# Order of the expert weight loads on the sync queue: gate and up chunks issued one expert ahead of the down chunks

A Trainium2 kernel in raw Bass, reviewed for correctness before it was run.

## The reference

~~~python
import math
import jax, jax.numpy as jnp
from jax import lax
import numpy as np
D_MODEL = 2048
BATCH = 1
SEQ = 256
DEPTH = 1
DEC_BATCH = 8
DEC_SEQ = 1
PAST_LEN = 2048
PAGE_SIZE = 128
S5_WIDTH = D_MODEL // 2
S5_GROUP = 16
S5_GROUPS = S5_WIDTH // S5_GROUP
S5_STATE = 64
HG_WIDTH = D_MODEL // 2
HG_HEAD_DIM = 128
HG_HEADS = HG_WIDTH // HG_HEAD_DIM
HG_CHUNK = 64
SPLIT_SIZES = (S5_WIDTH, HG_WIDTH, HG_WIDTH, HG_WIDTH, HG_WIDTH, D_MODEL, D_MODEL)
IN_COLS = sum(SPLIT_SIZES)
SPLIT_POINTS = tuple(np.cumsum(SPLIT_SIZES)[:-1].tolist())
N_GROUPS = 4
EXPERTS_PER_GROUP = 8
N_EXPERTS = N_GROUPS * EXPERTS_PER_GROUP
TOP_K = 2
D_EXPERT = 256
PLE_DIM = 256
DEEPNORM_ALPHA = (2 * DEPTH) ** 0.25
DEEPNORM_BETA = (8 * DEPTH) ** -0.25
LN_EPS = 1e-5
RMS_EPS = 1e-6
DT_MIN = 1e-3
DT_MAX = 1e-1
kernel_name = "s5_hgrn2_gated_parallel_hiermoe_decoder_step"
F32 = jnp.float32
def layer_norm(x, gain, bias):
    xf = x.astype(F32)
    mu = jnp.mean(xf, axis=-1, keepdims=True)
    var = jnp.mean(jnp.square(xf - mu), axis=-1, keepdims=True)
    return ((xf - mu) * lax.rsqrt(var + LN_EPS) * gain.astype(F32) + bias.astype(F32)).astype(x.dtype)
def rms_norm(x, gain):
    xf = x.astype(F32)
    return xf * lax.rsqrt(jnp.mean(jnp.square(xf), axis=-1, keepdims=True) + RMS_EPS) * gain.astype(F32)
def s5_mixer(u, s_re, s_im, lam_re, lam_im, log_dt, b_re, b_im, c_re, c_im, d_skip, w_glu):
    bt, t, _ = u.shape
    uf = u.astype(F32)
    dt = jnp.exp(log_dt.astype(F32))[:, None]
    lr = lam_re.astype(F32)
    li = lam_im.astype(F32)
    mag = jnp.exp(lr * dt)
    ab_re = mag * jnp.cos(li * dt)
    ab_im = mag * jnp.sin(li * dt)
    den = lr * lr + li * li
    nr = ab_re - 1.0
    zr = (nr * lr + ab_im * li) / den
    zi = (ab_im * lr - nr * li) / den
    bre = b_re.astype(F32)
    bim = b_im.astype(F32)
    bb_re = zr[..., None] * bre - zi[..., None] * bim
    bb_im = zr[..., None] * bim + zi[..., None] * bre
    ug = uf.reshape(bt, t, S5_GROUPS, S5_GROUP)
    bu_re = jnp.einsum('gnc,btgc->btgn', bb_re, ug)
    bu_im = jnp.einsum('gnc,btgc->btgn', bb_im, ug)
    sr = s_re.astype(F32)
    si = s_im.astype(F32)
    bu_re = bu_re.at[:, 0].add(ab_re * sr - ab_im * si)
    bu_im = bu_im.at[:, 0].add(ab_re * si + ab_im * sr)
    a_re = jnp.broadcast_to(ab_re, bu_re.shape)
    a_im = jnp.broadcast_to(ab_im, bu_im.shape)
    def combine(e1, e2):
        a1r, a1i, b1r, b1i = e1
        a2r, a2i, b2r, b2i = e2
        return (a2r * a1r - a2i * a1i,
                a2r * a1i + a2i * a1r,
                a2r * b1r - a2i * b1i + b2r,
                a2r * b1i + a2i * b1r + b2i)
    _, _, x_re, x_im = lax.associative_scan(combine, (a_re, a_im, bu_re, bu_im), axis=1)
    y = (jnp.einsum('gcn,btgn->btgc', c_re.astype(F32), x_re)
         - jnp.einsum('gcn,btgn->btgc', c_im.astype(F32), x_im))
    y = y.reshape(bt, t, S5_WIDTH) + d_skip.astype(F32) * uf
    y = jax.nn.gelu(y)
    y = y * jax.nn.sigmoid(y @ w_glu.astype(F32))
    return y.astype(u.dtype), x_re[:, -1], x_im[:, -1]
def gated_recurrence_blocks(q, k, v, logf, s0):
    bt, t, h, dk = q.shape
    c = min(HG_CHUNK, t)
    n_blocks = -(-t // c)
    pad = n_blocks * c - t
    if pad:
        pw = ((0, 0), (0, pad), (0, 0), (0, 0))
        q, k, v, logf = [jnp.pad(a, pw) for a in (q, k, v, logf)]
    def to_blocks(a):
        return jnp.moveaxis(a.reshape(bt, n_blocks, c, h, a.shape[-1]), 1, 0)
    causal = jnp.tril(jnp.ones((c, c), dtype=bool))[None, :, :, None, None]
    def step(s, blk):
        qc, kc, vc, gc = blk
        g_cum = jnp.cumsum(gc, axis=1)
        inter = jnp.einsum('bthk,bhkv->bthv', qc * jnp.exp(g_cum), s)
        diff = g_cum[:, :, None] - g_cum[:, None, :]
        decay = jnp.exp(jnp.where(causal, diff, -jnp.inf))
        scores = jnp.einsum('bthk,btshk,bshk->btsh', qc, decay, kc)
        intra = jnp.einsum('btsh,bshv->bthv', scores, vc)
        g_last = g_cum[:, -1]
        k_dec = kc * jnp.exp(g_last[:, None] - g_cum)
        s_new = jnp.exp(g_last)[..., None] * s + jnp.einsum('bshk,bshv->bhkv', k_dec, vc)
        return s_new, inter + intra
    s_fin, o = lax.scan(step, s0, (to_blocks(q), to_blocks(k), to_blocks(v), to_blocks(logf)))
    o = jnp.moveaxis(o, 0, 1).reshape(bt, n_blocks * c, h, v.shape[-1])[:, :t]
    return o, s_fin
def hgrn2_mixer(q_pre, f_pre, i_pre, g_pre, lb, s0, gn_gain):
    bt, t, _ = q_pre.shape
    shp = (bt, t, HG_HEADS, HG_HEAD_DIM)
    q = jax.nn.silu(q_pre.astype(F32)).reshape(shp)
    f = lb + (1.0 - lb) * jax.nn.sigmoid(f_pre.astype(F32))
    logf = jnp.log(f).reshape(shp)
    k = (1.0 - f).reshape(shp)
    v = i_pre.astype(F32).reshape(shp)
    o, s_new = gated_recurrence_blocks(q, k, v, logf, s0.astype(F32))
    o = rms_norm(o, gn_gain) * jax.nn.silu(g_pre.astype(F32).reshape(shp))
    return o.reshape(bt, t, HG_WIDTH).astype(q_pre.dtype), s_new
def hierarchical_moe(h, w_gr, b_gr, w_er, b_er, w_g, w_u, w_d):
    lead = h.shape[:-1]
    tok = h.reshape(-1, D_MODEL)
    grp_logits = (tok @ w_gr).astype(F32) + b_gr.astype(F32)
    grp_prob = jax.nn.softmax(grp_logits, axis=-1)
    grp_p, grp_idx = lax.top_k(grp_prob, 1)
    exp_logits = ((tok @ w_er).astype(F32) + b_er.astype(F32)).reshape(-1, N_GROUPS, EXPERTS_PER_GROUP)
    in_grp = jnp.einsum('mge,mg->me', exp_logits, jax.nn.one_hot(grp_idx[:, 0], N_GROUPS, dtype=F32))
    top_logit, top_local = lax.top_k(in_grp, TOP_K)
    top_w = jax.nn.softmax(top_logit, axis=-1) * grp_p
    top_e = grp_idx * EXPERTS_PER_GROUP + top_local
    combine = jnp.sum(jax.nn.one_hot(top_e, N_EXPERTS, dtype=F32) * top_w[..., None], axis=1)
    hid = jax.nn.silu(jnp.einsum('md,edf->mef', tok, w_g)) * jnp.einsum('md,edf->mef', tok, w_u)
    hid = hid * combine[:, :, None].astype(hid.dtype)
    out = jnp.einsum('mef,efd->md', hid, w_d)
    return out.reshape(*lead, D_MODEL)
def trunk_layer(x, p, s5_re, s5_im, hg_s, lb,
                w_in, lam_re, lam_im, log_dt, b_re, b_im, c_re, c_im, d_skip, w_glu, gn_gain,
                w_ba, w_bb, w_o, ln1_g, ln1_b,
                w_gr, b_gr, w_er, b_er, w_g, w_u, w_d,
                w_pp, w_pg, ln2_g, ln2_b):
    z = x @ w_in
    u_a, q_b, f_b, i_b, g_b, gate_a, gate_b = jnp.split(z, SPLIT_POINTS, axis=-1)
    y_a, s5_re_new, s5_im_new = s5_mixer(u_a, s5_re, s5_im, lam_re, lam_im, log_dt,
                                         b_re, b_im, c_re, c_im, d_skip, w_glu)
    y_b, hg_new = hgrn2_mixer(q_b, f_b, i_b, g_b, lb, hg_s, gn_gain)
    merged = jax.nn.sigmoid(gate_a) * (y_a @ w_ba) + jax.nn.sigmoid(gate_b) * (y_b @ w_bb)
    h = layer_norm(DEEPNORM_ALPHA * x + merged @ w_o, ln1_g, ln1_b)
    moe = hierarchical_moe(h, w_gr, b_gr, w_er, b_er, w_g, w_u, w_d)
    ple = jax.nn.sigmoid(h @ w_pg) * (p @ w_pp)
    x_new = layer_norm(DEEPNORM_ALPHA * h + moe + ple, ln2_g, ln2_b)
    return x_new, s5_re_new, s5_im_new, hg_new
def setup_inputs(seed: int = 0) -> dict:
    key = jax.random.key(seed)
    ks = iter(jax.random.split(key, 48))
    def nrm(shape, scale):
        return scale * jax.random.normal(next(ks), shape, F32)
    lam_im_base = jnp.pi * jnp.arange(S5_STATE, dtype=F32)
    return {
        "x_prompt": nrm((BATCH, SEQ, D_MODEL), 1.0),
        "x_sample": nrm((DEC_BATCH, DEC_SEQ, D_MODEL), 1.0),
        "p_prompt": nrm((DEPTH, BATCH, SEQ, PLE_DIM), 1.0),
        "p_sample": nrm((DEPTH, DEC_BATCH, DEC_SEQ, PLE_DIM), 1.0),
        "state_s5_re": nrm((DEPTH, DEC_BATCH, S5_GROUPS, S5_STATE), 0.5),
        "state_s5_im": nrm((DEPTH, DEC_BATCH, S5_GROUPS, S5_STATE), 0.5),
        "state_hgrn": nrm((DEPTH, DEC_BATCH, HG_HEADS, HG_HEAD_DIM, HG_HEAD_DIM), 0.5),
        "w_in": nrm((DEPTH, D_MODEL, IN_COLS), D_MODEL ** -0.5),
        "s5_lambda_re": -0.5 + nrm((DEPTH, S5_GROUPS, S5_STATE), 0.01),
        "s5_lambda_im": lam_im_base + nrm((DEPTH, S5_GROUPS, S5_STATE), 0.01),
        "s5_log_dt": jax.random.uniform(next(ks), (DEPTH, S5_GROUPS), F32,
                                        minval=math.log(DT_MIN), maxval=math.log(DT_MAX)),
        "s5_b_re": nrm((DEPTH, S5_GROUPS, S5_STATE, S5_GROUP), (2 * S5_GROUP) ** -0.5),
        "s5_b_im": nrm((DEPTH, S5_GROUPS, S5_STATE, S5_GROUP), (2 * S5_GROUP) ** -0.5),
        "s5_c_re": nrm((DEPTH, S5_GROUPS, S5_GROUP, S5_STATE), (2 * S5_STATE) ** -0.5),
        "s5_c_im": nrm((DEPTH, S5_GROUPS, S5_GROUP, S5_STATE), (2 * S5_STATE) ** -0.5),
        "s5_d": nrm((DEPTH, S5_WIDTH), 1.0),
        "s5_w_glu": nrm((DEPTH, S5_WIDTH, S5_WIDTH), S5_WIDTH ** -0.5),
        "hg_lower_bounds": 1.0 + nrm((DEPTH, HG_WIDTH), 0.3),
        "hg_norm_gain": 1.0 + nrm((DEPTH, HG_HEAD_DIM), 0.02),
        "w_branch_a": nrm((DEPTH, S5_WIDTH, D_MODEL), S5_WIDTH ** -0.5),
        "w_branch_b": nrm((DEPTH, HG_WIDTH, D_MODEL), HG_WIDTH ** -0.5),
        "w_out": nrm((DEPTH, D_MODEL, D_MODEL), DEEPNORM_BETA * D_MODEL ** -0.5),
        "ln1_gain": 1.0 + nrm((DEPTH, D_MODEL), 0.02),
        "ln1_bias": nrm((DEPTH, D_MODEL), 0.02),
        "w_group_router": nrm((DEPTH, D_MODEL, N_GROUPS), D_MODEL ** -0.5),
        "b_group_router": nrm((DEPTH, N_GROUPS), 0.01),
        "w_expert_router": nrm((DEPTH, D_MODEL, N_EXPERTS), D_MODEL ** -0.5),
        "b_expert_router": nrm((DEPTH, N_EXPERTS), 0.01),
        "w_exp_gate": nrm((DEPTH, N_EXPERTS, D_MODEL, D_EXPERT), D_MODEL ** -0.5),
        "w_exp_up": nrm((DEPTH, N_EXPERTS, D_MODEL, D_EXPERT), D_MODEL ** -0.5),
        "w_exp_down": nrm((DEPTH, N_EXPERTS, D_EXPERT, D_MODEL), DEEPNORM_BETA * D_EXPERT ** -0.5),
        "w_ple_proj": nrm((DEPTH, PLE_DIM, D_MODEL), DEEPNORM_BETA * PLE_DIM ** -0.5),
        "w_ple_gate": nrm((DEPTH, D_MODEL, D_MODEL), D_MODEL ** -0.5),
        "ln2_gain": 1.0 + nrm((DEPTH, D_MODEL), 0.02),
        "ln2_bias": nrm((DEPTH, D_MODEL), 0.02),
    }
def reference(x_prompt, x_sample, p_prompt, p_sample, state_s5_re, state_s5_im, state_hgrn,
              w_in, s5_lambda_re, s5_lambda_im, s5_log_dt, s5_b_re, s5_b_im, s5_c_re, s5_c_im,
              s5_d, s5_w_glu, hg_lower_bounds, hg_norm_gain, w_branch_a, w_branch_b, w_out,
              ln1_gain, ln1_bias, w_group_router, b_group_router, w_expert_router, b_expert_router,
              w_exp_gate, w_exp_up, w_exp_down, w_ple_proj, w_ple_gate, ln2_gain, ln2_bias):
    lb_soft = jax.nn.softmax(hg_lower_bounds.astype(F32), axis=0)
    lb_all = jnp.cumsum(lb_soft, axis=0) - lb_soft[0]
    bp = x_prompt.shape[0]
    zero_re = jnp.zeros((bp, S5_GROUPS, S5_STATE), F32)
    zero_hg = jnp.zeros((bp, HG_HEADS, HG_HEAD_DIM, HG_HEAD_DIM), F32)
    xp, xs = x_prompt, x_sample
    pr_re, pr_im, pr_hg, sm_re, sm_im, sm_hg = [], [], [], [], [], []
    for i in range(DEPTH):
        layer_w = (w_in[i], s5_lambda_re[i], s5_lambda_im[i], s5_log_dt[i], s5_b_re[i], s5_b_im[i],
                   s5_c_re[i], s5_c_im[i], s5_d[i], s5_w_glu[i], hg_norm_gain[i],
                   w_branch_a[i], w_branch_b[i], w_out[i], ln1_gain[i], ln1_bias[i],
                   w_group_router[i], b_group_router[i], w_expert_router[i], b_expert_router[i],
                   w_exp_gate[i], w_exp_up[i], w_exp_down[i], w_ple_proj[i], w_ple_gate[i],
                   ln2_gain[i], ln2_bias[i])
        xp, a_re, a_im, a_hg = trunk_layer(xp, p_prompt[i], zero_re, zero_re, zero_hg, lb_all[i], *layer_w)
        xs, b_re, b_im, b_hg = trunk_layer(xs, p_sample[i], state_s5_re[i], state_s5_im[i],
                                           state_hgrn[i], lb_all[i], *layer_w)
        pr_re.append(a_re); pr_im.append(a_im); pr_hg.append(a_hg)
        sm_re.append(b_re); sm_im.append(b_im); sm_hg.append(b_hg)
    return (xp, xs,
            jnp.stack(pr_re), jnp.stack(pr_im), jnp.stack(pr_hg),
            jnp.stack(sm_re), jnp.stack(sm_im), jnp.stack(sm_hg))
_drawn_inputs = setup_inputs
def setup_inputs(seed=0):
    import zlib
    import numpy as np
    out = dict(_drawn_inputs(seed))
    spreads = {}
    factors = {'s5_lambda_re': 16.411,
     'hg_norm_gain': 6.066,
     'b_group_router': 17.475,
     'b_expert_router': 6.472,
     'ln2_gain': 8.065,
     'ln2_bias': 8.131}
    for name, (base, spread) in spreads.items():
        noise = np.random.default_rng([zlib.crc32(name.encode()), seed]).standard_normal(out[name].shape)
        drawn = base * np.exp(spread * noise) if base else spread * noise
        out[name] = __import__('jax').numpy.asarray(drawn.astype(out[name].dtype))
    for name, factor in factors.items():
        out[name] = (out[name] * factor).astype(out[name].dtype)
    return out
~~~

## The kernel before

This version passed the check below.

Parts that the change does not touch are left out, as marked.

~~~python
from contextlib import ExitStack
import numpy as np
import concourse.bass as bass
from concourse import mybir
F32 = mybir.dt.float32
F32R = mybir.dt.float32r
I32 = mybir.dt.int32
U32 = mybir.dt.uint32
ALU = mybir.AluOpType
ACT = mybir.ActivationFunctionType
AX_X = mybir.AxisListType.X
P = 128
D = 2048
KD = D // P
T = 256
NB = 8
NT = T + NB
HALF = 128
W = 1024
KW = W // P
NST = 32
HEADS = 8
HG = 4
GROUPS, EPG, FE = 4, 8, 256
SLOTS = 128
ROUNDS = 3
ALPHA = 2.0 ** 0.25
LN_EPS, RMS_EPS = 1e-5, 1e-6
TOK = [(0, 128), (128, 128), (256, 8)]
LEVELS = [1, 2, 4, 8, 16, 32, 64]
C_ID, C_LT, C_IO, C_MJ, C_MC, C_MB, C_CS = 0, 128, 256, 384, 388, 390, 392
C_RS = 408
C_MASK = C_RS + 512
C_END = C_MASK + 8 * 128
# ... lines 35 to 52 left out
RD = 4
RH = 2
BLK_IN, BLK_GLU, BLK_BA, BLK_BB, BLK_O, BLK_PP, BLK_PG = 0, 18, 20, 24, 28, 32, 36
N_IN, N_GLU, N_BA, N_BB, N_O, N_PP, N_PG, N_END = 0, 72, 76, 84, 92, 108, 110, 126
SPLIT_IN = 8
# ... lines 58 to 61 left out
def build(nc, t, outs):
    base = (nc.sbuf_base + 63) // 64 * 64
    end = nc.sbuf_usable_end
    R_CONST = base
    R_XT = R_CONST + 17920
    R_Z = R_XT + KD * NT * 4
    ZSZ = KW * NT * 4
    R_GAB = R_Z + 5 * ZSZ
    R_RAW = R_GAB + 2 * KD * NT * 4
    R_HI = R_RAW + RD * 8192
    R_AR = R_HI + RH * 8192
# ... lines 73 to 108 left out
    XT = at("XT", R_XT, [P, KD, NT])
    U = at("U", R_Z, [P, KW, NT])
    Q = at("Q", R_Z + ZSZ, [P, KW, NT])
    FG = at("FG", R_Z + 2 * ZSZ, [P, KW, NT])
    IV = at("IV", R_Z + 3 * ZSZ, [P, KW, NT])
    G = at("G", R_Z + 4 * ZSZ, [P, KW, NT])
    GA = at("GA", R_GAB, [P, KD, NT])
    GB = at("GB", R_GAB + KD * NT * 4, [P, KD, NT])
    XH = at("XH", R_GAB, [P, KD, NT], F32R)
    XL = at("XL", R_GAB + KD * NT * 4, [P, KD, NT], F32R)
# ... lines 119 to 124 left out
    BBT = at("BBT", R_AR + 32768, [P, 2, KW, 128])
    CT = at("CT", R_AR + 40960, [P, 2, KW, 128])
# ... lines 127 to 150 left out
    PP = at("PP", R_AR, [P, HG, T])
    SS = at("SS", R_AR + 4096, [P, HG, T])
# ... lines 153 to 167 left out
    YGH = at("YGH", R_AR, [P, KW, NT], F32R)
    YGL = at("YGL", R_AR + ZSZ, [P, KW, NT], F32R)
    YAH = at("YAH", R_AR + 2 * ZSZ, [P, KW, NT], F32R)
    YAL = at("YAL", R_AR + 3 * ZSZ, [P, KW, NT], F32R)
    YBH = at("YBH", R_AR + 4 * ZSZ, [P, KW, NT], F32R)
    YBL = at("YBL", R_AR + 5 * ZSZ, [P, KW, NT], F32R)
    MH = at("MH", R_Z + ZSZ, [P, KD, NT], F32R)
    ML = at("ML", R_Z + 3 * ZSZ, [P, KD, NT], F32R)
# ... lines 176 to 184 left out
    HTH = at("HTH", R_GAB, [P, KD, NT], F32R)
    HTL = at("HTL", R_GAB + KD * NT * 4, [P, KD, NT], F32R)
    PPT = at("PPT", R_Z + 3 * ZSZ, [P, KD, NT])
# ... lines 188 to 193 left out
    XR = R_GAB
# ... lines 195 to 202 left out
    hidL = at("hidL", XR + 27648, [P, 2, SLOTS], F32R)
    combg = at("combg", XR + 28672, [P, 2, EPG])
    ln2 = at("ln2", R_Z + 3 * ZSZ, [P, 2, D])
    logit = at("logit", R_AR + 48032, [P, 3, 36])
# ... lines 207 to 217 left out
    oh = const("oh", [P, 3, GROUPS])
    comb8 = const("comb8", [P, 3, EPG])
    rank = const("rank", [P, 3, GROUPS])
    flagf = const("flagf", [P, 2])
    flag = const("flag", [P, 1], I32)
    with ExitStack() as ctx:
        def sem(name):
            return ctx.enter_context(nc.semaphore(name))
        bank = [ctx.enter_context(nc.psum_tensor(f"bank{n}", [P, 512], F32)) for n in range(8)]
# ... lines 227 to 281 left out
        d_land = [sem(f"down_landed{s}") for s in range(2)]
        g_hi, g_lo, g_used = sem("gate_up_high"), sem("gate_up_low"), sem("gate_up_used")
        d_hi, d_lo, d_used = sem("down_high"), sem("down_low"), sem("down_used")
        gu_ready, silu_done, hid_done = sem("gate_up_summed"), sem("silu_done"), sem("hidden_done")
        hidT_ready, hidT_hi, hidT_lo = sem("hidden_transposed"), sem("hidden_high"), sem("hidden_low")
# ... lines 287 to 340 left out
        def _(pe):
# ... lines 342 to 579 left out
                        for q in range(4):
                            last = nc.tensor.transpose(b[0:tn, q * 128:(q + 1) * 128],
                                                       src[:, 4 * j + q, t0:t0 + tn], ident[:, :])
                        last.then_inc(misc_ready, 1)
                return go
            pe.wait_ge(a_lo, 8)
            dense(N_O, N_PP, BLK_O, 4, MH, ML, to_tokens("h", XT, hpre, 0))
            stored("p0")
            stored("p1")
            for n in range(N_PP, N_PG):
                pe.wait_ge(lo_done, split_count(n) + 1)
                for half in range(2):
                    blk = BLK_PP + 2 * (n - N_PP) + half
                    for m in range(4):
                        pe.wait_ge(acc_read[m], blk)
                        for k in range(2):
                            cols = slice(k * 1024 + half * 512 + m * 128, k * 1024 + half * 512 + (m + 1) * 128)
                            last = mm3(bank[m][:, 0:NT], hi[:, split_count(n) % RH, cols], lo[:, n % RD, cols],
                                       pTh[:, k], pTl[:, k], k == 0, k == 1)
                        if (half, m) != (1, 3):
                            last.then_inc(acc_ready, 1)
                last.then_inc(chunk_used, 1)
            for k in range(KD):
                b = side(("ht", k))
                for tt, (t0, tn) in enumerate(TOK):
                    if k == 0:
                        pe.wait_ge(h_ready, tt + 1)
                    last = nc.tensor.transpose(b[:, t0:t0 + tn], htok[0:tn, tt, k * 128:(k + 1) * 128],
                                               ident[0:tn, 0:tn])
                last.then_inc(misc_ready, 1)
            b = side("log")
            pe.wait_ge(wr_lo, 1)
            stored(("ht", KD - 2))
            stored(("ht", KD - 1))
            for tt, (t0, tn) in enumerate(TOK):
                for k in range(KD):
                    last = mm3(b[0:tn, tt * 36:(tt + 1) * 36], HTH[:, k, t0:t0 + tn], HTL[:, k, t0:t0 + tn],
                               wrh[:, k], wrl[:, k], k == 0, k == KD - 1)
            last.then_inc(misc_ready, 1)
            def counts():
                b = side("rank")
                pe.wait_ge(oh_ready, 1)
                for tt, (t0, tn) in enumerate(TOK):
                    for s in range(tt):
                        mm(b[0:tn, tt * 4:(tt + 1) * 4], ones[:, 0:tn], oh[:, s], s == 0, False)
                    mm(b[0:tn, tt * 4:(tt + 1) * 4], lowtri[0:tn, 0:tn], oh[0:tn, tt], tt == 0, True)
                for tt, (t0, tn) in enumerate(TOK):
                    last = mm(b[:, 16:20], ones[0:tn, :], oh[0:tn, tt], tt == 0, tt == 2)
                last.then_inc(misc_ready, 1)
            def pg_after():
                go = to_tokens("ple", PPT, ple_ready, 0)
                def run(j):
                    if j == 2:
                        counts()
                    go(j)
                return run
            dense(N_PG, N_END, BLK_PG, 4, HTH, HTL, pg_after())
            def gather(rnd, g):
                gg = rnd * GROUPS + g
                pe.wait_ge(sel_ready, rnd + 1)
                b = side(("st", rnd, g))
                for tt, (t0, tn) in enumerate(TOK):
                    last = nc.tensor.transpose(b[:, t0:t0 + tn], Sel[0:tn, tt, g, :], ident[0:tn, 0:tn])
                last.then_inc(misc_ready, 1)
                b = side(("cg", rnd, g))
                for tt, (t0, tn) in enumerate(TOK):
                    last = mm(b[:, 0:EPG], Sel[0:tn, tt, g, :], comb8[0:tn, tt, :], tt == 0, tt == 2)
                last.then_inc(misc_ready, 1)
                for kq in range(4):
                    b = side(("ga", rnd, g, kq))
                    for q in range(4):
                        k = kq * 4 + q
                        for tt, (t0, tn) in enumerate(TOK):
                            hv = htok[0:tn, tt, :].rearrange("p (f k) -> p k f", k=KD)[:, k, :]
                            last = mm(b[:, q * 128:(q + 1) * 128], hv, Sel[0:tn, tt, g, :], tt == 0, tt == 2)
                    last.then_inc(misc_ready, 1)
            def scatter(rnd, g):
                gg = rnd * GROUPS + g
                pe.wait_ge(outg_done, 4 * (gg + 1))
                stored(("st", rnd, g))
                for tt, (t0, tn) in enumerate(TOK):
                    for nb in range(4):
                        b = side(("sc", rnd, g, tt, nb))
                        last = mm(b[0:tn, :], SelT[:, g % 2, t0:t0 + tn], outg[:, nb * 512:(nb + 1) * 512],
                                  True, True)
                        last.then_inc(misc_ready, 1)
            def gate_up(n, buf):
                for s in range(4):
                    pe.wait_ge(g_lo, 4 * n + s + 1)
                    for k in range(4):
                        kx = s * 4 + k
                        hs = mhi[s % 3][:, k * 512:(k + 1) * 512]
                        ls = mlo[s][:, k * 512:(k + 1) * 512]
                        mm(bank[4][:, :], hgh[:, buf, kx], hs, kx == 0, False)
                        mm(bank[4][:, :], hgl[:, buf, kx], hs, False, False)
                        last = mm(bank[4][:, :], hgh[:, buf, kx], ls, False, kx == 15)
                    last.then_inc(g_used, 1)
            def down(n, first, final):
                pe.wait_ge(hidT_lo, n + 1)
                for j in range(2):
                    pe.wait_ge(d_lo, 2 * n + j + 1)
                    for nb in range(4):
                        hs = mhi[(4 + j) % 3][:, nb * 512:(nb + 1) * 512]
                        ls = mlo[4 + j][:, nb * 512:(nb + 1) * 512]
                        st = first and j == 0
                        mm(bank[nb][:, :], hidH[:, j], hs, st, False)
                        mm(bank[nb][:, :], hidL[:, j], hs, False, False)
                        last = mm(bank[nb][:, :], hidH[:, j], ls, False, final and j == 1)
                    last.then_inc(d_used, 1)
            def turn(n):
                pe.wait_ge(hid_done, n + 1)
                for j in range(2):
                    last = nc.tensor.transpose(bank[5][:, j * 128:(j + 1) * 128],
                                               hid[:, :].rearrange("p (f j) -> p j f", j=2)[:, j, :],
                                               ident[:, :])
                last.then_inc(hidT_ready, 1)
            def expert_round(rnd):
                gather(rnd, 0)
                for g in range(GROUPS):
                    gg = rnd * GROUPS + g
                    n0 = EPG * gg
                    stored(("ga", rnd, g, 2))
                    stored(("ga", rnd, g, 3))
                    if n0:
                        pe.wait_ge(hid_done, n0)
                    gate_up(n0, gg % 2)
                    if g:
                        down(n0 - 1, False, True)
                    turn(n0)
                    pe.wait_ge(hid_done, n0 + 1)
                    gate_up(n0 + 1, gg % 2)
                    if gg:
                        pe.wait_ge(outg_done, 4 * gg)
                    else:
                        for m in range(4):
                            pe.wait_ge(acc_read[m], BLK_PG + 4)
                    down(n0, True, False)
                    if g:
                        scatter(rnd, g - 1)
                    if g + 1 < GROUPS:
                        gather(rnd, g + 1)
                    turn(n0 + 1)
                    with pe.Fori(n0 + 2, n0 + EPG) as n:
                        pe.wait_ge(hid_done, n)
                        gate_up(n, gg % 2)
                        down(n - 1, False, False)
                        turn(n)
                down(EPG * GROUPS * (rnd + 1) - 1, False, True)
                scatter(rnd, GROUPS - 1)
            expert_round(0)
            pe.wait_ge(flag_ready, 1)
            more = pe.value_load(flag[0:1, 0:1], min_val=0, max_val=1)
            with pe.If(more > 0):
                for rnd in range(1, ROUNDS):
                    expert_round(rnd)
        @block.sync
        def _(sp):
            for n in range(N_END):
                if n >= RD:
                    sp.wait_ge(chunk_used, n - RD + 1)
                c = chunk(n)
                sp.dma_start(raw[:, n % RD, :].rearrange("p (k n) -> p k n", k=c.shape[1]), c).then_inc(
                    landed[n % RD], 16)
            def gate_up_chunk(e, s):
                for i, w in enumerate((t["w_exp_gate"], t["w_exp_up"])):
                    src = w[0, bass.ds(e, 1)].rearrange("a (p k) f -> p (a k) f", p=P)[:, 4 * s:4 * s + 4, :]
                    dst = mraw[s].rearrange("p (k i f) -> p k i f", k=4, i=2)[:, :, i, :]
                    sp.dma_start(dst, src).then_inc(g_land[s], 16)
            def down_chunk(e, j):
                src = t["w_exp_down"][0, bass.ds(e, 1)].rearrange("a (p j) d -> p (a j) d", p=P)[:, j, :]
                sp.dma_start(mraw[4 + j], src).then_inc(d_land[j], 16)
            def expert_round(rnd):
                n0 = EPG * GROUPS * rnd
                for s in range(4):
                    if rnd:
                        sp.wait_ge(g_used, 4 * n0 - 3 + s)
                    else:
                        sp.wait_ge(chunk_used, max(n for n in range(N_END) if n % RD == s) + 1)
                    gate_up_chunk(0, s)
                for j in range(2):
                    if rnd:
                        sp.wait_ge(d_used, 2 * n0 - 1 + j)
                    else:
                        sp.wait_ge(chunk_used, N_END)
                    down_chunk(0, j)
                with sp.Fori(1, EPG * GROUPS) as e:
                    for s in range(4):
                        sp.wait_ge(g_used, 4 * n0 + 4 * e + s - 3)
                        gate_up_chunk(e, s)
                    for j in range(2):
                        sp.wait_ge(d_used, 2 * n0 + 2 * e + j - 1)
                        down_chunk(e, j)
            expert_round(0)
            sp.wait_ge(flag_ready, 1)
            more = sp.value_load(flag[0:1, 0:1], min_val=0, max_val=1)
            with sp.If(more > 0):
                for rnd in range(1, ROUNDS):
                    expert_round(rnd)
            y = outs
            for tt, (t0, tn) in enumerate(TOK):
                sp.wait_ge(f_out, tt + 1)
                dst = y[0][0, t0:t0 + tn, :] if tt < 2 else y[1].rearrange("b a d -> (b a) d")
                sp.dma_start(dst, atok[0:tn, tt, :]).then_inc(y_out, 16)
            sp.wait_ge(y_out, 48)
        @block.gpsimd
        def _(pool):
            def state_view(x, h):
                return x[0, :, h].rearrange("b k v -> k b v")
            pool.wait_ge(outT, 1)
            for ri in range(2):
                pool.dma_start(outs[2 + ri].rearrange("a b (t g) n -> (a b t) (g n)", g=2),
                               finT[:, ri, :]).then_inc(st_out, 16)
            pool.wait_ge(outT, 2)
            for ri in range(2):
                pool.dma_start(outs[5 + ri][0].rearrange("(r b) (t g) n -> (b t) r (g n)", r=2, g=2),
                               xs[:, ri, :].rearrange("p (r n) -> p r n", r=2)).then_inc(st_out, 16)
            pool.wait_ge(xt_used, NST)
            for h in range(2):
                pool.dma_start(stS[:, h % 2], state_view(t["state_hgrn"], h)).then_inc(h_stq[h % 2], 16)
            for h in range(HEADS):
                hg, hh = divmod(h, HG)
                side_read(pool, ("sv", hg))
                if h:
                    last = misc[("ou", (h - 1) // HG, (h - 1) % HG, 1)]
                    pool.wait_ge(misc_ready, last + 1)
                nc.gpsimd.tensor_tensor(
                    svblk[:, :, :],
                    svtok[:, hh * 128:(hh + 1) * 128].unsqueeze(1).to_broadcast([NB, NB, 128]),
                    ident[0:NB, 0:NB].unsqueeze(2).to_broadcast([NB, NB, 128]), ALU.mult).then_inc(h_blk, 1)
                if 0 < h < HEADS - 1:
                    o = h - 1
                    pool.wait_ge(misc_ready, misc[("o", o // HG, o % HG)] + 1)
                    pool.wait_ge(h_sto[o % 2], 16 * (o // 2 + 1))
                    pool.dma_start(stS[:, o % 2], state_view(t["state_hgrn"], o + 2)).then_inc(h_stq[o % 2], 16)
                pool.wait_ge(h_new, h + 1)
                pool.dma_start(state_view(outs[7], h), stS[:, h % 2]).then_inc(h_sto[h % 2], 16)
                if hh == HG - 1:
                    pool.wait_ge(h_fin, hg + 1)
                    pool.dma_start(outs[4][0, 0, hg * HG:(hg + 1) * HG].rearrange("h k v -> k h v"),
                                   Sf[:, :, :]).then_inc(st_out, 16)
            pool.wait_ge(a_lo, 2)
            pool.dma_start(ptok[:, 0:2, :], t["p_prompt"][0, 0].rearrange("(t p) c -> p t c", p=P)).then_inc(
                p_ld, 16)
            pool.dma_start(ptok[0:NB, 2, :], t["p_sample"][0].rearrange("b a c -> (b a) c")).then_inc(p_ld, 32)
            pool.wait_ge(chunk_used, N_O)
            for i, n in enumerate(("ln1_gain", "ln1_bias")):
                pool.dma_start(ln1[:, i, :], t[n].to_broadcast([P, D])).then_inc(ln_ld, 16)
            pool.dma_start(wrr[:, :, 0:4], t["w_group_router"][0].rearrange("(k p) g -> p k g", p=P)).then_inc(
                r_ld, 16)
            pool.dma_start(wrr[:, :, 4:36], t["w_expert_router"][0].rearrange("(k p) g -> p k g", p=P)).then_inc(
                r_ld, 16)
            pool.dma_start(rbias[:, 0:4], t["b_group_router"].to_broadcast([P, 4])).then_inc(r_ld, 16)
            pool.dma_start(rbias[:, 4:36], t["b_expert_router"].to_broadcast([P, 32])).then_inc(r_ld, 16)
            pool.wait_ge(misc_ready, misc[("ple", 3, 2)] + 1)
            for i, n in enumerate(("ln2_gain", "ln2_bias")):
                pool.dma_start(ln2[:, i, :], t[n].to_broadcast([P, D])).then_inc(ln2_ld, 16)
            pool.wait_ge(st_out, 16 * 6)
            for i in range(2):
                pool.wait_ge(h_sto[i], 16 * 4)
        @block.scalar
        def _(act):
            def side(name):
                n = misc[name]
                act.wait_ge(misc_ready, n + 1)
                return bank[6 + n % 2], misc_read[n % 2]
            cc = t["consts"]
            act.dma_start(xtok[:, 0:2, :], t["x_prompt"][0].rearrange("(t p) d -> p t d", p=P)).then_inc(s_x, 32)
            act.dma_start(xtok[0:NB, 2, :], t["x_sample"].rearrange("b a d -> (b a) d")).then_inc(s_x, 16)
            act.dma_start(ident[:, :], cc[:, C_ID:C_ID + 128]).then_inc(s_const, 16)
            act.dma_start(lowtri[:, :], cc[:, C_LT:C_LT + 128]).then_inc(s_const, 16)
            act.dma_start(iota[:, :], cc[:, C_IO:C_IO + 128]).then_inc(s_const, 16)
            act.dma_start(small[:, :], cc[:, C_MJ:C_MJ + 24]).then_inc(s_const, 16)
            act.dma_start(rowsel[:, :, :], cc[0:HG, C_RS:C_RS + 512].rearrange("p (h n) -> p h n", h=HG)).then_inc(
                s_const, 16)
            act.dma_start(masks[:, :, :], cc[:, C_MASK:C_END].rearrange("p (h n) -> p h n", h=8)).then_inc(
                s_const, 16)
            act.dma_start(dtn[:, :], t["s5_log_dt"][0].rearrange("(t g) -> t g", g=2)).then_inc(s_par, 16)
            for i, n in enumerate(("s5_lambda_re", "s5_lambda_im")):
                act.dma_start(parnat[:, i, :], t[n][0].rearrange("(t g) n -> t (g n)", g=2)).then_inc(s_par, 16)
            for i, n in enumerate(("s5_b_re", "s5_b_im")):
                act.dma_start(braw[:, i], t[n][0].rearrange("(t g) n c -> (g n) t c", g=2)).then_inc(s_bc, 16)
            for i, n in enumerate(("s5_c_re", "s5_c_im")):
                act.dma_start(craw[:, i], t[n][0].rearrange("(k g) c n -> (g c) k n", g=8)).then_inc(s_bc, 16)
            for i, n in enumerate(("state_s5_re", "state_s5_im")):
                act.dma_start(snat[:, i], t[n][0].rearrange("(r b) (t g) n -> (b t) r (g n)", r=2, g=2)).then_inc(
                    s_bc, 16)
            with nc.allow_non_contiguous_dma(reason="three short vectors, a feature on each partition"):
                act.dma_start(dskip[:, :], t["s5_d"][0].rearrange("(k p) -> p k", p=P)).then_inc(s_vec, 16)
                act.dma_start(lbraw[:, :], t["hg_lower_bounds"][0].rearrange("(k p) -> p k", p=P)).then_inc(
                    s_vec, 16)
                act.dma_start(gnorm[:, :], t["hg_norm_gain"][0].rearrange("(k p) -> p k", p=P)).then_inc(s_vec, 16)
            act.wait_ge(s_par, 48)
            nc.scalar.activation(dtn[:, :], dtn[:, :], ACT.Exp).then_inc(dt_exp, 1)
            for k in range(KD):
                b, read = side(("x", k))
                nc.scalar.activation(XH[:, k, :], b[:, 0:NT], ACT.Copy).then_inc(xh_done, 1)
            def high(n):
                s = split_count(n)
                act.wait_ge(landed[n % RD], 16 * (n // RD + 1))
                if s >= RH:
                    prev = n - RH if n - RH >= N_GLU or n < N_GLU else 4 * SPLIT_IN - RH + (n - N_GLU)
                    act.wait_ge(chunk_used, prev + 1)
                nc.scalar.activation(hi[:, s % RH, :], raw[:, n % RD, :], ACT.Copy).then_inc(hi_done, 1)
            def hgrn(hg, p):
                if p == 0:
                    for n, name in enumerate((("v", hg, 0), ("v", hg, 1), ("sv", hg), ("sk", hg))):
                        b, read = side(name)
                        if n < 2:
                            nc.scalar.activation(vtok[:, n].rearrange("p h v -> p (h v)"), b[:, :],
                                                 ACT.Copy).then_inc(read, 1)
                        else:
                            nc.scalar.activation((svtok, sktok)[n - 2][:, :], b[0:NB, :], ACT.Copy).then_inc(
                                read, 1)
                if p == 8:
                    for c in range(2):
                        b, read = side(("k", hg, c))
                        nc.scalar.activation(ktok[:, c].rearrange("p h v -> p (h v)"), b[:, :],
                                             ACT.Copy).then_inc(read, 1)
                if p == 9:
                    b, read = side(("S", hg, 0))
                    nc.scalar.activation(S0[:, :, :].rearrange("p h v -> p (h v)"), b[:, :],
                                         ACT.Copy).then_inc(read, 1)
                if 11 <= p <= 14:
                    hh = p - 11
                    b, read = side(("o", hg, hh))
                    nc.scalar.activation(O4[:, hh, :], b[:, 0:NT], ACT.Copy)
                    nc.scalar.activation(sq[:, hh, :], b[:, 0:NT], ACT.Square).then_inc(read, 1)
                if p == 15:
                    act.wait_ge(h_ms, hg + 1)
                    nc.scalar.activation(rr[:, 1, :], rr[:, 0, :], ACT.Sqrt).then_inc(h_sqrt, 1)
            high(0)
            for c in range(N_GLU):
                blk = c // 4
                if c + 1 < 4 * SPLIT_IN:
                    high(c + 1)
                if c == 1:
                    act.wait_ge(ang_ready, 1)
                    nc.scalar.activation(par[:, 5], par[:, 4], ACT.Abs).then_inc(abs_done, 1)
                    nc.scalar.activation(par[:, 3], par[:, 3], ACT.Exp).then_inc(trig_done, 1)
                if c == 2:
                    act.wait_ge(ang_ready, 2)
                    nc.scalar.activation(Pi[:, :, 0], par[:, 4], ACT.Sin).then_inc(trig_done, 1)
                    nc.scalar.activation(Pr[:, :, 0], par[:, 5], ACT.Sin).then_inc(trig_done, 1)
                if c == 5 or c == 6:
                    for ri in range(2):
                        for half in range(2):
                            b, read = side((c, ri, half))
                            dst = (BBT, CT)[c - 5][:, ri, half * 4:half * 4 + 4, :].rearrange("p k n -> p (k n)")
                            nc.scalar.activation(dst, b[:, :], ACT.Copy,
                                                 scale=-1.0 if c == 6 and ri else 1.0).then_inc(read, 1)
                if c == 7:
                    b, read = side("s")
                    nc.scalar.activation(sT[:, :, :].rearrange("p r n -> p (r n)"), b[:, :], ACT.Copy).then_inc(
                        read, 1)
                if c == S5_END + 1:
                    act.wait_ge(yt_ready, KW)
                    nc.scalar.activation(U[:, :, :], U[:, :, :], ACT.Gelu_apprx_tanh).then_inc(gelu_done, 1)
                for hg, p in hg_at.get(c, []):
                    hgrn(hg, p)
                if c % 4 == 3:
                    for m in range(4):
                        J = blk * 4 + m
                        summed(act, blk, m)
                        src = bank[m][:, 0:NT]
                        z, j = J // KW, J % KW
                        if z in (1, 4):
                            n = (z == 4) * KW + j
                            act.wait_ge(acc_read[(m + 2) % 4], blk + (m >= 2))
                            nc.scalar.activation(sigtmp[:, n % 2, :], src, ACT.Sigmoid).then_inc(sig_ready, 1)
                            continue
                        if z == 3 and m == 0:
                            act.wait_ge(blk_ready, 2)
                        if z == 5 and j == 0:
                            act.wait_ge(chunk_used, 4 * SPLIT_IN)
                        dst = (U, Q, FG, IV, G)[z][:, j] if z < 5 else (
                            GA[:, J - 5 * KW] if J < 5 * KW + KD else GB[:, J - 5 * KW - KD])
                        nc.scalar.activation(dst, src, ACT.Copy if z in (0, 3) else ACT.Sigmoid).then_inc(
                            acc_read[m], 1)
# ... lines 958 to 1029 left out
            def gather(rnd, g):
# ... lines 1031 to 1033 left out
                b, read = side(("cg", rnd, g))
                nc.scalar.activation(combg[:, g % 2, :], b[:, 0:EPG], ACT.Copy).then_inc(read, 1)
                for kq in range(4):
                    b, read = side(("ga", rnd, g, kq))
                    nc.scalar.activation(hgh[:, gg % 2, 4 * kq:4 * kq + 4, :].rearrange("p k s -> p (k s)"),
                                         b[:, :], ACT.Copy).then_inc(hg_hi, 1)
            def highs(n, which):
                for s in which:
                    if s < 4:
                        act.wait_ge(g_land[s], 32 * n + 32)
                        if s == 3:
                            act.wait_ge(g_used, 4 * n + 1)
                        elif s == 0 and not (isinstance(n, int) and n == 0):
                            act.wait_ge(g_used, 4 * n)
                        elif s in (1, 2) and not (isinstance(n, int) and n < 2):
                            act.wait_ge(d_used, 2 * n - 4 + s)
                        nc.scalar.activation(mhi[s % 3], mraw[s], ACT.Copy).then_inc(g_hi, 1)
                    else:
                        act.wait_ge(d_land[s - 4], 16 * n)
                        act.wait_ge(g_used, 4 * n + s - 2)
                        nc.scalar.activation(mhi[s % 3], mraw[s], ACT.Copy).then_inc(d_hi, 1)
            def silu(n):
                act.wait_ge(g_used, 4 * n)
                if not (isinstance(n, int) and n < 2):
                    act.wait_ge(hid_done, n - 1)
# ... lines 1059 to 1063 left out
            def store(gg):
                for nb in range(4):
                    if nb == 0:
                        act.wait_ge(d_used, 2 * EPG * (gg + 1))
                        if gg:
                            last = misc[("sc", (gg - 1) // GROUPS, (gg - 1) % GROUPS, 2, 3)]
# ... lines 1070 to 1078 left out
            def expert_round(rnd):
                gather(rnd, 0)
                for g in range(GROUPS):
                    gg = rnd * GROUPS + g
                    n0 = EPG * gg
                    if n0 == 0:
                        highs(0, (0, 1, 2, 3))
                    elif g == 0:
                        act.wait_ge(d_used, 2 * n0)
                        highs(n0, (0, 1, 2, 3))
                    else:
# ... lines 1090 to 1095 left out
                    if g + 1 < GROUPS:
                        gather(rnd, g + 1)
                    with act.Fori(n0 + 2, n0 + EPG) as n:
                        turn(n)
                n1 = EPG * GROUPS * (rnd + 1)
                silu(n1)
                hidden(n1)
# ... lines 1103 to 1108 left out
            more = act.value_load(flag[0:1, 0:1], min_val=0, max_val=1)
            with act.If(more > 0):
                for rnd in range(1, ROUNDS):
                    expert_round(rnd)
# ... lines 1113 to 1119 left out
        def _(dve):
# ... lines 1121 to 1440 left out
            for c in range(N_GLU):
# ... lines 1442 to 1481 left out
                if c % 4 == 3 and blk in (2, 3, 8, 9):
                    for m in range(4):
                        J = 4 * blk + m
# ... lines 1485 to 1597 left out
            for n in range(N_GLU, N_END):
                for ahead in ahead_of(n):
                    low(ahead)
                if n < N_BA and n % 2 == 1:
                    blk = (n - N_GLU) // 2
                    for m in range(4):
                        J = 4 * blk + m
# ... lines 1605 to 1614 left out
                if N_BA <= n < N_BB and n % 2 == 1:
                    for m in range(4):
                        J = 4 * ((n - N_BA) // 2) + m
# ... lines 1618 to 1620 left out
                if N_BB <= n < N_O and n % 2 == 1:
                    blk = (n - N_BB) // 2
                    for m in range(4):
                        J = 4 * blk + m
# ... lines 1625 to 1645 left out
                if N_O <= n < N_PP and (n - N_O) % 4 == 3:
                    for m in range(4):
                        J = n - N_O - 3 + m
# ... lines 1649 to 1683 left out
                if n >= N_PG:
                    i = n - N_PG
                    if i % 4 == 3:
                        for m in range(4):
                            J = i - 3 + m
# ... lines 1689 to 1745 left out
            def expert_round(rnd):
# ... lines 1747 to 1753 left out
                for g in range(GROUPS):
                    gg = rnd * GROUPS + g
                    n0 = EPG * gg
                    if g == 0:
                        lows(n0, (0, 1, 2, 3))
                    else:
                        turn(n0, g - 1, slice(EPG - 1, EPG))
                    side_read(dve, ("cg", rnd, g))
                    turn(n0 + 1, g, slice(0, 1))
                    if g:
                        scatter(rnd, g - 1)
                    if g + 1 < GROUPS:
                        gather(rnd, g + 1)
                    with dve.Fori(n0 + 2, n0 + EPG) as n:
                        turn(n, g, bass.ds(n - (n0 + 1), 1))
                n1 = EPG * GROUPS * (rnd + 1)
                hidden(n1, GROUPS - 1, slice(EPG - 1, EPG))
                hidden_low(n1)
                for s in (4, 5):
# ... lines 1773 to 1777 left out
            more = dve.value_load(flag[0:1, 0:1], min_val=0, max_val=1)
            with dve.If(more > 0):
                for rnd in range(1, ROUNDS):
                    expert_round(rnd)
# ... lines 1782 to 1805 left out
_INS = ["x_prompt", "x_sample", "p_prompt", "p_sample", "state_s5_re", "state_s5_im", "state_hgrn", "w_in",
# ... lines 1807 to 1810 left out
_OUTS = [(1, T, D), (NB, 1, D), (1, 1, 64, 64), (1, 1, 64, 64), (1, 1, HEADS, 128, 128),
         (1, NB, 64, 64), (1, NB, 64, 64), (1, NB, HEADS, 128, 128)]
def kernel(**inputs):
    import concourse.bacc as _bacc
    from concourse.bass_utils import run_bass_kernel_spmd as _run
    nc = _bacc.Bacc("TRN2", target_bir_lowering=False, num_devices=1, dynamic_dma_scratch_size=8192)
    arrays, args = {}, {}
    for name in _INS + ["consts"]:
        a = shape_constants() if name == "consts" else np.ascontiguousarray(inputs[name])
        arrays[f"in_{name}"] = a
        args[name] = nc.dram_tensor(f"in_{name}", a.shape, mybir.dt.from_np(a.dtype), kind="ExternalInput").ap()
    outs = [nc.dram_tensor(f"out_{i}", shape, F32, kind="ExternalOutput").ap() for i, shape in enumerate(_OUTS)]
# ... lines 1823 to 1826 left out
~~~

## The change

The sync engine used to issue gate/up and then down for each expert, so the next expert's gate/up load sat behind a wait for the previous expert's down projection. The new order loads expert 1's gate/up before the loop. Inside the loop it issues gate/up of expert `e + 1` before down of expert `e`, and it loads the last down chunk after the loop. Each staging slot is still refilled only after the tensor engine reports that slot used, so the gate/up stream runs ahead with no extra memory.

~~~diff
--- before.py
+++ after.py
@@ -761,15 +761,21 @@
                         sp.wait_ge(d_used, 2 * n0 - 1 + j)
                     else:
                         sp.wait_ge(chunk_used, N_END)
                     down_chunk(0, j)
-                with sp.Fori(1, EPG * GROUPS) as e:
+                for s in range(4):
+                    sp.wait_ge(g_used, 4 * n0 + s + 1)
+                    gate_up_chunk(1, s)
+                with sp.Fori(1, EPG * GROUPS - 1) as e:
                     for s in range(4):
-                        sp.wait_ge(g_used, 4 * n0 + 4 * e + s - 3)
-                        gate_up_chunk(e, s)
+                        sp.wait_ge(g_used, 4 * n0 + 4 * e + s + 1)
+                        gate_up_chunk(e + 1, s)
                     for j in range(2):
                         sp.wait_ge(d_used, 2 * n0 + 2 * e + j - 1)
                         down_chunk(e, j)
+                for j in range(2):
+                    sp.wait_ge(d_used, 2 * n0 + 2 * (EPG * GROUPS - 1) + j - 1)
+                    down_chunk(EPG * GROUPS - 1, j)
             expert_round(0)
             sp.wait_ge(flag_ready, 1)
             more = sp.value_load(flag[0:1, 0:1], min_val=0, max_val=1)
             with sp.If(more > 0):
~~~

## The check

The check is the build for the chip, then a run in the instruction-level simulator with its race detector on. The run must end, and the outputs must be finite and agree with the reference within bounds. The ways it can end:

A. it passes
B. a data race: two accesses to the same memory (SBUF, PSUM or DRAM) that nothing orders, a PSUM bank conflict among them
C. a semaphore race: a wait that different increments can meet, or an increment or clear that is not ordered with a wait and can change what the wait sees
D. deadlock or hang: instructions wait on each other for ever, whether the build finds the cycle, the simulator stops, or the run times out
E. NaN or inf turns up in an output or on the way
F. wrong values: finite, but they differ from the reference by more than the check allows
G. a read of memory that was never written or still holds another tile's data, or an access out of bounds
H. the build refuses the kernel: no space, an operand or instruction that the hardware rules do not allow, or a check of the builder such as low-precision accumulation
I. the chip stops the program with an error

## The review, before the run

Only the sync program changes. The questions are whether each load keeps its guard, whether the new order can block, and whether another engine relied on the old order.

**Coverage.** Gate/up loads are expert 0, expert 1, then `e + 1` for `e` = 1..30, which gives 0..31 once each. Down loads are 0, then 1..30 in the loop, then `EPG * GROUPS - 1` = 31. The slice `bass.ds(e + 1, 1)` reaches 31 on an axis of 32. The old loop already reached 31 with `Fori(1, 32)`.

**`mraw[s]`, gate/up.** The reload for expert `e + 1` waits for `4 * n0 + 4 * e + s + 1`. The tensor engine's increment for stage s of expert `n0 + e` makes `g_used` exactly that. The old wait for the same chunk had the same value under a shifted index, and the peeled chunk 1 waits for `4 * n0 + s + 1`, which also matches. The increment follows `pe.wait_ge(g_lo, 4 * n + s + 1)`, so the rounding and residual passes should have read the slot by then.

**`mraw[4 + j]`, down.** The loop wait is unchanged. The peeled wait is `2 * n0 + 61 + j`, which is stage j of expert 30's down.

**`g_land` and `d_land`.** A gate/up chunk is two transfers of 16, and the scalar engine waits for `32 * n + 32`. The Trainium skill's page "DMA: Bandwidth & Descriptors" warns that two transfers in flight on one semaphore can satisfy a wait early. Here the next generation for slot s starts only after the previous one landed and was consumed, and each wait needs the full total of its generation.

**Blocking.** The sync order is gu0, d0, gu1, gu2, d1, gu3, d2, and so on. The tensor order is gate_up(0), gate_up(1), down(0), gate_up(2), down(1), and so on.
- gu2 needs gate_up(1), and d1 needs down(0). Both come before gate_up(2) and down(1).
- In general gu(e+1) needs gate_up(e), and d(e) needs down(e-1).
- d(e) is first needed by `highs(e + 1, (4, 5))`. It is issued after gu(e+1) and before gu(e+2), so nothing in gate_up(e+1) has to finish first.
- Group boundaries keep gate_up(n0), down(n0-1), gate_up(n0+1), down(n0). Scatter and gather do not wait on the sync engine.
- For rounds 1 and 2, gu0 waits for `4 * n0 - 3 + s`, stage s of the last expert, as before. The peeled d31 comes before the flag wait, and the tensor engine finishes that down inside its own round.

**Lost ordering: the place that deserves the least trust.** Previously gu(n) followed d(n-1), which waited for down(n-2). The arrival of gate/up n therefore implied that down(n-2) was finished. Now gu(n) can land while down(n-2) still reads `mhi[1]` and `mhi[2]`, because stages 4 and 5 share those slots through `mhi[s % 3]`.
- The guard is `act.wait_ge(d_used, 2 * n - 4 + s)`. For s = 1 it is 2n-3, the count after down(n-2) stage 0. For s = 2 it is 2n-2, the count after stage 1. Both are exact.
- n = 1 skips this guard, but its s = 0 pass waits for `g_used` 4, and no down pass has used the slots yet.
- Slot 0 is guarded by `4 * n` and `4 * n + 1`.
- At the start of a later round, `act.wait_ge(d_used, 2 * n0)` covers the last down.

The vector engine's residual code is not shown. If it protects `mlo[s]` only through the landing chain, that chain still contains `g_used` for the previous expert, and `mlo[4 + j]` still has `d_used`. `hidH` and `hidL` follow the transposes, which the tensor engine issues after the preceding down. `combg` and `hgh` depend on the gather order, not on the sync engine.

**PSUM, shapes, numerics.** Banks, matmul flags, layouts and arithmetic are unchanged. The same bytes reach the same slots, and no new buffer is read.

Chances: A 94%, B 2%, C 1%, D 1.5%, E 0.2%, F 0.5%, G 0.3%, H 0.4%, I 0.1%.

Forecast: A

## The result

The version passed the check.

## Which parts matter

Each of these was run through the same check:

- the change without its part at lines 765 to 768 (from `with sp.Fori(1, EPG * GROUPS) as e:`) of the kernel before: failed with a data race ("RaceCondition: Single-core race (core 0) / WRITE(raw4_150) without proper synchronization with prior op WRITE(raw4_150) that updates down_landed0 to 512, but this WRITE only waited on down_landed0 >= 496. Both are SDMA packets (numbered per (queue, engine) ring, over the whole run, in the order their producers registered them): prior is packets on HWDGE queue of SP (qSPDynamicHW) engines 0,1,2,3,4,5,6,7,8,9,10,11,12,13,14,15 (#444 on engine 0); current is packets on HWDGE queue of SP (qSPDynamicHW) engines 0,1,2,3,4,5,6,7,8,9,10,11,12,13,14,15 (#446 on e")
- the change without its part at lines 772 to 772 (from `expert_round(0)`) of the kernel before: deadlocked ("DeadlockException: Deadlock detected! / simulate(): machine quiescent with 54 timeline(s) still parked — deadlock: /   core 0 I-11426: parked on SemWait { wait: SyncWait { sync_type: semaphore, id: 224, ant_name: Some("final_ready"), wait_mode: sem_ge_imm, wait_value: Some(1), wait_reg: None }, receive_overhead_ns: 0 }")

## Why

**Coverage of the down loads.** The down loads are 0 before the loop, 1 to 30 in `with sp.Fori(1, EPG * GROUPS - 1) as e:`, and 31 after it. The shortened bound and the peeled tail belong together, and both runs with a part left out fail at this seam.

- With the old loop restored and the tail kept, expert 31's down chunk is loaded twice. Both copies wait only for `2 * n0 + 61 + j` on `d_used`, which is expert 30's down stage j. Nothing makes the second write wait for the first. The tool reports a prior write that takes `down_landed0` to 512 while the current one waited only for 496. That is 32 loads against 31, at 16 each, so the duplicate is in round 0.
- With the tail dropped, the sync code runs from the loop for experts 1 to 30 straight to its flag wait. In the scalar code, staging expert 31's down weights calls for `act.wait_ge(d_land[s - 4], 16 * n)` with n = 32, that is 512. Round 0 issues only 31 loads, worth 496, before the flag wait. That is the likely root of the deadlock. The one line printed names a wait on `final_ready`; the link between the two runs through lines left out.

**Coverage of the gate/up loads.** Experts 0 and 1 come before the loop, and `gate_up_chunk(e + 1, s)` covers 2 to 31. Each is loaded once.

**Reuse of `mraw[s]`.** The load for expert `e + 1` waits for `4 * n0 + 4 * e + s + 1`, exactly the count after stage s of expert e. The peeled expert 1 waits for `4 * n0 + s + 1`. These match the old values with the index shifted. Leaving the old `- 3` beside `e + 1` would let the load start four increments early, over a slot still in use (not run).

**Order of issue.** Sync issues gu(e+1), d(e), gu(e+2). The tensor loop runs `gate_up(n, gg % 2)` and then `down(n - 1, False, False)`. gu(e+1) waits for gate_up(e), and d(e) waits for down(e-1); neither depends on d(e) or on a later load, so the stream does not block itself. With gu(e+3) ahead of d(e) it would: gu(e+3) needs gate_up(e+2), which stands behind down(e), which needs d(e) (not run).

**Order lost by the change.** Before, gu(n) followed d(n-1), which had waited for down(n-2). That implied order is gone, while stages 1 and 4, and 2 and 5, share slots through `mhi[s % 3]`. The scalar engine has its own guard: `act.wait_ge(d_used, 2 * n - 4 + s)` gives 2n-3 and 2n-2, the counts after down(n-2)'s two stages. For n = 1 the s = 0 pass waits for `g_used` 4, after which the tensor engine's reads of expert 0's gate/up high parts are over; its down parts are staged later. Had this guard existed only through the load order, the change would have opened a race here (not run).

**Not settled.** The vector engine's residual code is left out, so its guards on `mraw` and `mlo` rest on the clean pass. Whether rounds 1 and 2 ran depends on the flag, which is not printed. No run shows whether the reordering saves time.

## On a chip

The loads themselves wait on `g_used` and `d_used`. Ahead of those counts the scalar engine waits for the full totals of `g_land` and `d_land`, which fits the skill page "DMA: Bandwidth & Descriptors", where only the full increment of 16 means that all of a transfer's data has landed. The simulator pass leaves open whether loading ahead shortens the run on a chip, and nothing shown measures it.

## The review in hindsight

The review forecast a pass and was right. Three steps decided it. It counted the loads: gate/up 0 to 31 once each, and down 0, then 1 to 30, then 31. In the two runs with a part left out, which fail, the count of down loads for each slot in round 0 becomes 33 or 31.

It wrote the sync order beside the tensor order and showed that gu(e+1) needs gate_up(e) and that d(e) needs down(e-1), so that neither waits on a later load; the pass bears this out.

It also asked what order the old sequence had implied and found the one that was lost: down(n-2) finished before gu(n) landed. It then closed that with the exact values of `act.wait_ge(d_used, 2 * n - 4 + s)`, and handled n = 1 separately. It stated that the vector engine's residual code was not visible.

There is no real flaw in its argument.

## What to carry to other kernels

When a load is moved one trip ahead, list the indices from prologue, loop and tail and check that each occurs exactly once. In the runs above, a duplicate load was a race on the staging slot, and a missing load ended in a deadlock. Then recompute each wait for the shifted index, write the issuing engine's order beside the consumer's, and look for an order that the old sequence gave for nothing and that another engine must now enforce by its own wait.
